# A change to a kernel

A Trainium2 kernel in Tile for eight cores. Each change is traced through the code before it is run; then its result is given, and at the end why.

## The inputs

From the reference program:

~~~python
D_MODEL = 1024
BATCH = 1
SEQ = 256
DEPTH = 1
MIX_WIDTH = D_MODEL
HEAD_DIM = 64
RWKV_WIDTH = MIX_WIDTH // 2
RWKV_HEADS = RWKV_WIDTH // HEAD_DIM
MOBA_WIDTH = MIX_WIDTH - RWKV_WIDTH
MOBA_HEADS = MOBA_WIDTH // HEAD_DIM
DECAY_LORA = 64
ICLR_LORA = 64
GATE_LORA = 128
DECAY_SCALE = math.exp(-0.5)
GN_EPS = 64e-5
MOBA_BLOCK = 256
MOBA_TOPK = 3
MOBA_Q_CHUNK = 32
MEM_LEN = 256
XATTN_HEADS = 4
XATTN_HEAD_DIM = D_MODEL // XATTN_HEADS
D_FF = 4 * D_MODEL
NORM_EPS = 1e-6
RWKV_IN = 3 * RWKV_WIDTH + DECAY_LORA + ICLR_LORA + GATE_LORA
MOBA_IN = 3 * MOBA_WIDTH
IN_WIDTH = RWKV_IN + MOBA_IN
kernel_name = "hymba_rwkv7_moba_xattn_sqrelu"
_drawn_inputs = setup_float32
def setup_float32(seed: int = 0) -> dict:
    key = jax.random.key(0)
    ks = jax.random.split(key, 26)
    L = DEPTH
    f32 = jnp.float32
    nrm = lambda k, shape, s: jax.random.normal(k, shape, f32) * s
    return {
        "x": nrm(ks[0], (BATCH, SEQ, D_MODEL), 1.0),
        "mem": nrm(ks[1], (BATCH, MEM_LEN, D_MODEL), 1.0),
        "norm_mix": 1.0 + nrm(ks[2], (L, D_MODEL), 0.02),
        "w_in": nrm(ks[3], (L, D_MODEL, IN_WIDTH), D_MODEL ** -0.5),
        "rwkv_mu": jax.random.uniform(ks[4], (L, RWKV_IN), f32),
        "rwkv_w0": jax.random.uniform(ks[5], (L, RWKV_WIDTH), f32, -3.0, 1.0),
        "rwkv_w_up": nrm(ks[6], (L, DECAY_LORA, RWKV_WIDTH), 0.1 * DECAY_LORA ** -0.5),
        "rwkv_a0": nrm(ks[7], (L, RWKV_WIDTH), 0.1),
        "rwkv_a_up": nrm(ks[8], (L, ICLR_LORA, RWKV_WIDTH), 0.1 * ICLR_LORA ** -0.5),
        "rwkv_g_up": nrm(ks[9], (L, GATE_LORA, RWKV_WIDTH), GATE_LORA ** -0.5),
        "rwkv_k_k": 0.85 + nrm(ks[10], (L, RWKV_WIDTH), 0.02),
        "rwkv_k_a": 1.0 + nrm(ks[11], (L, RWKV_WIDTH), 0.02),
        "rwkv_r_k": nrm(ks[12], (L, RWKV_HEADS, HEAD_DIM), 0.1),
        "rwkv_ln_w": 1.0 + nrm(ks[13], (L, RWKV_WIDTH), 0.02),
        "rwkv_ln_b": nrm(ks[14], (L, RWKV_WIDTH), 0.01),
        "w_mix_out": nrm(ks[15], (L, MIX_WIDTH, D_MODEL), MIX_WIDTH ** -0.5),
        "norm_xattn": 1.0 + nrm(ks[16], (L, D_MODEL), 0.02),
        "norm_mem": 1.0 + nrm(ks[17], (L, D_MODEL), 0.02),
        "w_xq": nrm(ks[18], (L, D_MODEL, D_MODEL), D_MODEL ** -0.5),
        "w_xkv": nrm(ks[19], (L, D_MODEL, 2 * D_MODEL), D_MODEL ** -0.5),
        "w_xo": nrm(ks[20], (L, D_MODEL, D_MODEL), D_MODEL ** -0.5),
        "norm_ffn": 1.0 + nrm(ks[21], (L, D_MODEL), 0.02),
        "w_ff1": nrm(ks[22], (L, D_MODEL, D_FF), D_MODEL ** -0.5),
        "w_ff2": nrm(ks[23], (L, D_FF, D_MODEL), D_FF ** -0.5),
        "norm_final": 1.0 + nrm(ks[24], (D_MODEL,), 0.02),
    }
def setup_float32(seed=0):
    import zlib
    import numpy as np
    out = dict(_drawn_inputs(seed))
    spreads = {}
    factors = {'norm_mix': 3.729,
     'rwkv_w_up': 8.0,
     'rwkv_a0': 3.055,
     'rwkv_a_up': 3.557,
     'rwkv_k_k': 200.0,
     'rwkv_k_a': 6.699,
     'rwkv_ln_w': 49.143,
     'rwkv_ln_b': 172.425,
     'norm_xattn': 8.0,
     'norm_mem': 8.0,
     'norm_ffn': 16.98,
     'norm_final': 23.547}
    for name, (base, spread) in spreads.items():
        noise = np.random.default_rng([zlib.crc32(name.encode()), seed]).standard_normal(out[name].shape)
        drawn = base * np.exp(spread * noise) if base else spread * noise
        out[name] = __import__('jax').numpy.asarray(drawn.astype(out[name].dtype))
    for name, factor in factors.items():
        out[name] = (out[name] * factor).astype(out[name].dtype)
    return out
def setup_inputs():
    return {k: jnp.asarray(v).astype(jnp.bfloat16) for k, v in setup_float32(0).items()}
~~~

## The kernel

This version passes the check below. Parts that the changes do not touch are left out, as marked.

~~~python
import math
import numpy as np
import ml_dtypes
from concourse import mybir, bass
BF = mybir.dt.bfloat16
F32 = mybir.dt.float32
ACT = mybir.ActivationFunctionType
ALU = mybir.AluOpType
AX = mybir.AxisListType
GROUPS = [list(range(8))]
EPS = 1e-6
GN_EPS = 64e-5
SDEC = 0.5 * math.exp(-0.5)
def input_shard_spec():
    a = ("core_a", "core_b", "hbm")
    return {
# ... lines 17 to 27 left out
        "w_xo": (None, ("core_a", "core_b"), None),
        "w_ff1": (None, None, a),
        "w_ff2": (None, a, None),
    }
def _consts():
# ... lines 33 to 40 left out
    obd = blk(64)
    late = [obd, 0.5 * lev(1), 0.5 * up.T, 0.5 * upi, up, upi] + [lev(l) + eye for l in range(2, 8)]
    late = np.concatenate(late, axis=1)
    t = i % 32
    g = (t[:, None] == t[None, :]).astype(np.float32)
    caus = np.where(i[None, :] <= i[:, None], 0.0, -1e30).astype(np.float32)
    r = np.arange(8)
    sel = (r[None, None, :] == 4 * r[None, :2, None] + (i // 32)[:, None, None]).astype(np.float32).reshape(128, 16)
    f = np.concatenate([g, caus, eye - obd / 64, sel], axis=1)
    bf = ml_dtypes.bfloat16
    return eye.astype(bf), eye, late.astype(bf), f
def kernel(tc, ins, outs):
    nc = tc.nc
    pid = nc.sync.partition_id()
    eye_np, eyef_np, late_np, f_np = _consts()
    c_eye = nc.inline_tensor(eye_np, name="ceye")
# ... lines 57 to 70 stand in the diff
        STT = nc.vector.scalar_tensor_tensor
        act = nc.scalar.activation
        w_in = ins["w_in"]
        mu = ins["rwkv_mu"]
        hd = pid // 2
        xt = S([128, 2, 1024], BF, "xt")
        ident = S([128, 128], BF, "ident")
        identf = S([128, 128], F32, "identf")
# ... lines 79 to 82 left out
        wh = {}
        def load_head(nm, base):
            wh[nm] = S([128, 8, 64], BF, "w_" + nm)
            nc.sync.dma_start(
                out=wh[nm][:],
                in_=w_in[0, :, bass.ds(pid * 64 + base, 64)].rearrange("(k p) n -> p k n", p=128))
        nc.sync.dma_start(out=xt[:, 0, :], in_=ins["x"][0, 0:128, :])
        nc.sync.dma_start(out=xt[:, 1, :], in_=ins["x"][0, 128:256, :])
        nc.scalar.dma_start(out=ident[:], in_=c_eye[:, :])
        nc.scalar.dma_start(out=nmix[:], in_=ins["norm_mix"][0].rearrange("(k p) -> k p", p=128))
        nc.scalar.dma_start(out=identf[:], in_=c_eyef[:, :])
        nc.sync.dma_start(
            out=prow[0:3, 0:64],
            in_=mu[0, 0:1536].rearrange("(a b) -> a b", b=512)[:, bass.ds(pid * 64, 64)])
# ... lines 97 to 104 left out
        gup = S([128, 64], BF, "gup")
        nmem = S([8, 128], BF, "nmem")
# ... lines 107 to 112 left out
        nhalf = S([128, 2], F32, "nhalf")
        nc.vector.memset(nhalf[:], -0.5)
        uT = S([128, 8, 257], BF, "uT")
# ... lines 116 to 120 left out
        rsf = S([128, 257], F32, "rsf")
# ... lines 122 to 126 left out
        nc.sync.dma_start(out=prow2[0:1, 0:64], in_=ins["rwkv_r_k"][0])
        for i, n in enumerate(("rwkv_ln_w", "rwkv_ln_b")):
            nc.sync.dma_start(out=prow2[1 + i:2 + i, 0:64], in_=ins[n][0:1, :])
        nc.sync.dma_start(out=nmem[:], in_=ins["norm_mem"][0].rearrange("(k p) -> k p", p=128))
# ... lines 131 to 137 left out
        gmat, caus, cbd = cf[:, 0:128], cf[:, 128:256], cf[:, 256:384]
        sel = cf[:, 384:400].rearrange("p (a r) -> p a r", r=8)
        obd, m_z1, m_lo, m_rb = late[:, 0, :], late[:, 1, :], late[:, 2, :], late[:, 3, :]
        m_k = late[:, 4:6, :]
        wmqk = S([128, 8, 2, 64], BF, "wmqk")
        wmv = S([128, 8, 64], BF, "wmv")
        for i in range(2):
            nc.sync.dma_start(
                out=wmqk[:, :, i, :],
                in_=w_in[0, :, bass.ds(pid * 64 + 1792 + 512 * i, 64)].rearrange("(k p) n -> p k n", p=128))
        nc.sync.dma_start(
            out=wmv[:], in_=w_in[0, :, bass.ds(pid * 64 + 2816, 64)].rearrange("(k p) n -> p k n", p=128))
        memt = S([128, 2, 1024], BF, "memt")
        nc.sync.dma_start(out=memt[:], in_=ins["mem"][0].rearrange("(b p) n -> p b n", p=128))
        wxq = S([128, 8, 256], BF, "wxq")
        nc.sync.dma_start(out=wxq[:], in_=ins["w_xq"][0].rearrange("(k p) n -> p k n", p=128))
        wmix = S([128, 8, 1024], BF, "wmix")
        for i in range(2):
# ... lines 156 to 161 stand in the diff
                out=xres[32 * j:32 * j + 32, :], in_=ins["x"][0, bass.ds(pid * 32, 32), 256 * j:256 * j + 256])
        gains = {}
        def load_gain(n):
            g = S([128, 256], BF, "g_" + n)
            src = ins[n][0] if n != "norm_final" else ins[n]
            for j in range(4):
                nc.sync.dma_start(
# ... lines 169 to 187 stand in the diff
            tc.add_manual_dep(
                d.ins, inst.ins.name,
                mybir.DependencyInfo(mybir.DependencyClass.Sync, mybir.DependencyReason.DATA), reason="dma order")
        def col(t, i):
            return t[:, i:i + 1]
# ... lines 193 to 195 left out
        def heat(n):
            pw = PX("pwarm")
            for _ in range(n):
                mm(pw[:, 0:256], lhsT=warm[:, 0:128], rhs=warm[:], start=True, stop=True)
        def powm(x, name, n):
            r = S([128, n], F32, name)
            nc.gpsimd.tensor_tensor(out=r[:], in0=x, in1=nhalf[:, 0:n], op=ALU.pow)
            return r
        heat(16)
        psn = PS("psn", BF)
        nc.tensor.transpose(psn[:, 0:8], nmix[:], ident[0:8, 0:8])
# ... lines 207 to 210 left out
        rsx = S([128, 2], F32, "rsx")
        for b in range(2):
            junk = S([128, 1024], BF, f"xjunk{b}")
            act(out=junk[:], in_=xt[:, b, :], func=ACT.Square, accum_out=ssx[:, b:b + 1])
        def x_rs(b):
            TS(out=msx[:, b:b + 1], in0=ssx[:, b:b + 1], scalar1=1.0 / 1024, scalar2=EPS, op0=ALU.mult, op1=ALU.add)
# ... lines 217 to 223 stand in the diff
            if k < 6:
                TS(out=uT[:, k, 1:257], in0=pt[:, 0:256], scalar1=col(gT, k), scalar2=None, op0=ALU.mult)
            else:
                act(out=uT[:, k, 1:257], in_=pt[:, 0:256], func=ACT.Copy, scale=col(gT, k))
# ... lines 228 to 230 left out
                x_rs(1)
        nc.gpsimd.tensor_copy(out=prow[0:9, 64:128], in_=prow[0:9, 0:64])
# ... lines 233 to 239 stand in the diff
                    mm(ps[64 * c:64 * c + 64, 0:129], lhsT=w[:, k, :], rhs=uT[:, k, 128 * c:128 * c + 129],
                       start=(k == 0), stop=(k == 7))
            return ps
        def mix_a(ps, n, rst, name):
            zs = S([128, n + 1], F32, "zs_" + name)
            TT(out=zs[:], in0=ps[:, 0:n + 1], in1=rst[:, 0:n + 1], op=ALU.mult)
            return zs
        def mix_b(zs, i, n, dt, name):
            t = S([128, n], F32, "mt_" + name)
            m = S([128, n], dt, "m_" + name)
            act(out=t[:], in_=zs[:, 1:n + 1], func=ACT.Copy, scale=col(OM, i))
            return t, m
        def mix_c(zs, tm, i, n):
            t, m = tm
            STT(out=m[:], in0=zs[:, 0:n], scalar=col(P, i), in1=t[:], op0=ALU.mult, op1=ALU.add)
            return m
        pz_k = zcp(wh["k"], "k")
        prs = PX("prs")
        for b in range(2):
            mm(prs[:, 128 * b:128 * b + 128], lhsT=rsx[:, b:b + 1].broadcast_to([128, 128]), rhs=identf[:],
               start=True, stop=True)
        psp_ = PX("pspar", BF)
        nc.tensor.transpose(psp_[:, 0:9], prow[:], ident[0:9, 0:9])
        P = S([128, 13], F32, "P")
# ... lines 264 to 267 left out
        nc.scalar.copy(out=rscp[0:64, 1:129], in_=prs[0:64, 0:128])
        nc.vector.tensor_copy(out=P[:, 0:9], in_=psp_[:, 0:9])
        nc.gpsimd.tensor_scalar(out=OM[:, 0:5], in0=P[:, 0:5], scalar1=-1.0, scalar2=1.0, op0=ALU.mult, op1=ALU.add)
        nc.gpsimd.tensor_scalar(out=HP[:, 5:9], in0=P[:, 5:9], scalar1=0.5, scalar2=None, op0=ALU.mult)
        nc.gpsimd.tensor_scalar(out=C0[:], in0=HP[:, 8:9], scalar1=-1.0, scalar2=1.0, op0=ALU.mult, op1=ALU.add)
        nc.scalar.copy(out=rsf[:, 1:257], in_=prs[:, 0:256])
        pz_wd = zcp(wl[:, :, 0:64], "wd")
        pz_ad = zcp(wl[:, :, 64:128], "ad")
# ... lines 276 to 278 left out
        mk = mix_c(zs_k, mtk, 1, 128)
        mtwd = mix_b(zs_wd, 3, 128, F32, "wd")
        zs_ad = mix_a(pz_ad, 128, rscp, "ad")
        sq = S([128, 128], BF, "sq")
# ... lines 283 to 295 stand in the diff
            x = S([128, 2], F32, name + "_x")
            TS(out=x[:], in0=p2[:, 0:2], scalar1=a, scalar2=b, op0=op0, op1=op1)
            return powm(x[:], name + "_r", 2)
# ... lines 299 to 306 stand in the diff
        twd = S([128, 128], BF, "twd")
        act(out=twd[:], in_=mwd[:], func=ACT.Tanh)
        mad = mix_c(zs_ad, mtad, 4, 128)
        psw = PS("psw")
        mm(psw[:, 0:128], lhsT=wupbd[:], rhs=twd[:], start=True, stop=True)
        psa = PS("psa")
        mm(psa[:, 0:128], lhsT=aupbd[:], rhs=mad[:], start=True, stop=True)
        th = S([128, 128], F32, "th")
        act(out=th[:], in_=psw[:, 0:128], func=ACT.Tanh, scale=0.5, bias=col(HP, 5))
        zs_r = mix_a(pz_r, 128, rscp, "r")
# ... lines 317 to 322 stand in the diff
        zs_v = mix_a(pz_v, 128, rscp, "v")
        mtr = mix_b(zs_r, 0, 128, F32, "r")
        nc.vector.tensor_tensor_scan(
            out=cs[:, 1:129], data0=ones[:], data1=th[:], initial=0.0, op0=ALU.add, op1=ALU.add)
        cb = S([128, 2], F32, "cb")
        TS(out=cb[:, 0:1], in0=cs[:, 64:65], scalar1=SDEC, scalar2=None, op0=ALU.mult)
        TS(out=cb[:, 1:2], in0=cs[:, 64:65], scalar1=-SDEC, scalar2=None, op0=ALU.mult)
# ... lines 330 to 332 left out
        act(out=EW[:], in_=cs[:], func=ACT.Exp, scale=-SDEC, bias=cb[:, 0:1])
        act(out=EWi[:], in_=cs[:, 1:129], func=ACT.Exp, scale=SDEC, bias=cb[:, 1:2])
        act(out=emid[:], in_=cs[:, 64:65], func=ACT.Exp, scale=-SDEC)
        kkn = S([128, 128], F32, "kkn")
        STT(out=kkn[:], in0=mk[:], scalar=col(P, 7), in1=inv[:, 0:128], op0=ALU.mult, op1=ALU.mult)
        b2 = S([128, 128], F32, "b2")
        STT(out=b2[:], in0=ta[:], scalar=1.0, in1=kkn[:], op0=ALU.add, op1=ALU.mult)
        ar = S([128, 2, 128], BF, "ar")
        STT(out=ar[:, 0, :], in0=kkn[:], scalar=-1.0, in1=EW[:, 0:128], op0=ALU.mult, op1=ALU.mult)
        be = S([128, 128], BF, "be")
        TT(out=be[:], in0=b2[:], in1=EWi[:], op=ALU.mult)
        ka = S([128, 128], F32, "ka")
        nc.gpsimd.tensor_scalar(out=ka[:], in0=ta[:], scalar1=col(HP, 8), scalar2=C0[:], op0=ALU.mult, op1=ALU.add)
        kp = S([128, 128], F32, "kp")
        nc.gpsimd.tensor_tensor(out=kp[:], in0=mk[:], in1=ka[:], op=ALU.mult)
        kap = S([128, 128], BF, "kap")
        nc.gpsimd.tensor_tensor(out=kap[:], in0=kp[:], in1=EWi[:], op=ALU.mult)
        mtv = mix_b(zs_v, 2, 128, F32, "v")
        mr = mix_c(zs_r, mtr, 0, 128)
        TT(out=ar[:, 1, :], in0=mr[:], in1=EW[:, 1:129], op=ALU.mult)
        Z1, M, RB, RA = [None] * 2, [None] * 2, [None] * 2, [None] * 2
        pas, pks, AKRK = [], [], []
        for c in range(2):
# ... lines 356 to 362 stand in the diff
            TT(out=z[:], in0=pas[c][:, 128:256], in1=m_z1, op=ALU.mult)
            Z1[c] = z
            m = S([128, 128], BF, f"m0_{c}")
            TT(out=m[:], in0=pas[c][:, 0:128], in1=m_lo, op=ALU.mult)
            M[c] = m
        mv = mix_c(zs_v, mtv, 2, 128)
        zs_gd = mix_a(pgd, 256, rsf, "gd")
        nc.gpsimd.tensor_copy(out=prow2[0:3, 64:128], in_=prow2[0:3, 0:64])
        psp2 = PS("pspar2", BF)
        nc.tensor.transpose(psp2[:, 0:4], prow2[:], ident[0:4, 0:4])
        nc.vector.tensor_copy(out=P[:, 9:13], in_=psp2[:, 0:4])
        nc.gpsimd.tensor_scalar(
# ... lines 375 to 388 stand in the diff
            k_ = S([128, 2, 128], BF, f"akrk_{c}")
# ... lines 390 to 396 stand in the diff
        glw = S([128, 128], F32, "glw")
# ... lines 398 to 403 stand in the diff
            for c in range(2):
                if l < 7:
                    pA = PS(f"pA{c}_{l}")
                    mm(pA[:, 0:128], lhsT=ident[:], rhs=ident[:], start=True, stop=False)
                    if l == 1:
                        mm(pA[:, 0:128], lhsT=M[c][:], rhs=ident[:], start=False, stop=False)
# ... lines 410 to 412 left out
                    nIZ[c] = S([128, 128], BF, f"iz{c}_{l + 1}")
                    TT(out=nIZ[c][:], in0=pA[:, 0:128], in1=late[:, 4 + l + 1, :], op=ALU.mult)
                if l < 6:
                    pB = PS(f"pB{c}_{l}")
                    if l == 1:
                        mm(pB[:, 0:128], lhsT=ident[:], rhs=M[c][:], start=True, stop=False)
# ... lines 419 to 421 left out
                    nM[c] = S([128, 128], BF, f"m{c}_{l}")
                    nc.scalar.copy(out=nM[c][:], in_=pB[:, 0:128])
            if l == 1:
                for c in range(2):
                    p0 = PS(f"pr{c}")
                    mm(p0[:, 0:64], lhsT=AKRK[c][:, 0, :], rhs=Vt[:, c, :], start=True, stop=True)
                    nc.scalar.copy(out=RA[c][:, 0:64], in_=p0[:, 0:64])
            for c in range(2):
                w = 64 * (c + 1)
                pC = PS(f"pC{c}_{l}")
                if l == 1:
                    mm(pC[:, 0:w], lhsT=ident[:], rhs=RA[c][:], start=True, stop=False)
# ... lines 434 to 436 left out
                nRA[c] = S([128, w], BF, f"ra{c}_{l}")
                if c == 0:
                    nc.vector.tensor_copy(out=nRA[c][:], in_=pC[:, 0:w])
# ... lines 440 to 452 stand in the diff
                nc.gpsimd.tensor_scalar(
                    out=bks[:, 1, :], in0=kap[:], scalar1=EW[:, 128:129], scalar2=None, op0=ALU.mult)
            if l == 5:
                pbk = PS("pbk", BF)
                for i in range(2):
# ... lines 458 to 463 stand in the diff
        ST = S([128, 64], BF, "ST")
        TS(out=ST[64:128, :], in0=pst[64:128, 0:64], scalar1=emid[64:128, :], scalar2=None, op0=ALU.mult)
        ph = PS("ph")
        mm(ph[64:128, 0:128], lhsT=RA[1][:, 64:128], rhs=RB[1][:], start=True, stop=True)
        HT = S([128, 128], BF, "HT")
        TT(out=HT[64:128, :], in0=ph[64:128, 0:128], in1=ar[64:128, 1, :], op=ALU.add)
        py = PS("py")
        mm(py[0:64, 0:128], lhsT=Vt[:, 0, :], rhs=AKRK[0][:, 1, :], start=True, stop=False)
        mm(py[0:64, 0:128], lhsT=RA[0][:], rhs=RB[0][:], start=False, stop=True)
# ... lines 473 to 651 stand in the diff
                yall[:], ysend[:].rearrange("p (s f) -> p s f", f=32),
                remote_sem=cc.sems[0], rearrange="R p S f -> S p R f")
            cc.wait_inc(cc.sems[0], inc, acquire=[yall[:]])
        def project(lhs, w, name):
            ps = PS("pj_" + name)
            for k in range(8):
                for j in range(4):
                    mm(ps[32 * j:32 * j + 32, 0:256], lhsT=lhs(k), rhs=w[:, k, 256 * j:256 * j + 256],
                       start=(k == 0), stop=(k == 7))
            return ps
        def mean_sq(h, name, out=None):
            junk = S([128, 256], BF, name + "_j")
            part = S([128, 1], F32, name + "_part")
            act(out=junk[:], in_=h[:], func=ACT.Square, accum_out=part[:])
            pt = PS(name + "_pt")
            mm(pt[:, 0:1], lhsT=gmat, rhs=part[:], start=True, stop=True)
            ms = None
            if out is None:
                ms = S([128, 1], F32, name + "_ms")
                out = ms[:]
            TS(out=out, in0=pt[:, 0:1], scalar1=1.0 / 1024, scalar2=EPS, op0=ALU.mult, op1=ALU.add)
            return ms
        def turned(src, name):
            pt = PS(name + "_ptr", BF)
            for hh in range(2):
                nc.tensor.transpose(pt[:, 128 * hh:128 * hh + 128], src[:, 128 * hh:128 * hh + 128], ident[:])
            return pt
        def turn(src, name, eng):
            pt = turned(src, name)
            o = S([128, 2, 4, 32], BF, name + "_T")
            nc.vector.tensor_copy(out=o[:], in_=pt[:, 0:256].rearrange("p (h j t) -> p h j t", h=2, j=4))
            return o
        def gained(h, n):
            o = S([128, 256], BF, "hg_" + n)
            TT(out=o[:], in0=h[:], in1=gains[n][:], op=ALU.mult)
# ... lines 687 to 699 stand in the diff
        hpay = S([128, 256], BF, "hpay")
        pht = turned(gained(h1, "norm_xattn"), "hT")
        ms1 = mean_sq(h1, "n1")
        nc.vector.tensor_copy(
            out=hpay[:, 0:256].rearrange("p (t j h) -> p h j t", j=4, h=2),
# ... lines 705 to 710 stand in the diff
            inc0 = cc.remote_dma_broadcast_einops(
                mall[:], ms1[:], remote_sem=cc.sems[0], repeat="R p f -> S p R f")
# ... lines 713 to 715 left out
            cc.wait_inc(cc.sems[1], inc, acquire=[hall[:]])
        msel = S([128, 2, 8], F32, "msel")
# ... lines 718 to 724 stand in the diff
        rst = powm(mst[:], "rst", 2)
        r16 = S([128, 2], F32, "r16")
# ... lines 727 to 730 left out
        for tt in range(2):
            psx = PS(f"psx{tt}")
            for k in range(8):
                mm(psx[:, 0:256], lhsT=hl(tt, k), rhs=QK[:, k, :], start=(k == 0), stop=(k == 7))
            xmx = S([128, 1], F32, f"xmx{tt}")
            nc.vector.tensor_reduce(out=xmx[:], in_=psx[:, 0:256], axis=AX.X, op=ALU.max, negate=True)
            nb = S([128, 1], F32, f"nb{tt}")
            TT(out=nb[:], in0=xmx[:], in1=r16[:, tt:tt + 1], op=ALU.mult)
            xe = S([128, 256], F32, f"xe{tt}")
            xsm = S([128, 1], F32, f"xsm{tt}")
            act(out=xe[:], in_=psx[:, 0:256], func=ACT.Exp, bias=nb[:], scale=r16[:, tt:tt + 1], accum_out=xsm[:])
            xri = S([128, 1], F32, f"xri{tt}")
            nc.vector.reciprocal(out=xri[:], in_=xsm[:])
            en = S([128, 256], BF, f"en{tt}")
            TS(out=en[:], in0=xe[:], scalar1=xri[:], scalar2=None, op0=ALU.mult)
            pe_ = turned(en, f"eT{tt}")
            nc.scalar.copy(out=eT[:, :, tt, :], in_=pe_[:, 0:256].rearrange("p (m t) -> p m t", m=2))
        xpart = S([128, 8, 128], BF, "xpart")
        for tt in range(2):
            pxo = PS(f"pxo{tt}")
            for s_ in range(4):
                for mb in range(2):
# ... lines 753 to 770 left out
        TT(out=h2[:], in0=pxs[:, 0:256], in1=h1[:], op=ALU.add)
# ... lines 772 to 774 left out
        nc.vector.reciprocal(out=rq2[:], in_=ms2[:])
# ... lines 776 to 834 left out
~~~

## The check

Each version is built for the chip and then run in the instruction-level simulator with its race detector on. The run must end, and the outputs must be finite and agree with the reference within bounds. A version can fail by a data race, a semaphore race, a deadlock, NaN or inf, wrong values, a read of memory that it has not written, or a refusal by the build. The simulator fills memory that was never written with NaN and refuses most reads of bytes that still belong to an earlier tile. Tile gives a tile its slot at its first write; tiles of one tag take their slots in the order in which the code first writes them, while other ready work may be reordered; a deadlock over slots is found when the kernel is built.

## Change 1, to the kernel above

~~~diff
--- before.py
+++ after.py
@@ -57,14 +57,16 @@
     c_eyef = nc.inline_tensor(eyef_np, name="ceyef")
     c_late = nc.inline_tensor(late_np, name="clate")
     c_f = nc.inline_tensor(f_np, name="cfp")
-    with tc.sbuf_pool(name="sb", bufs=1) as sb, tc.psum_pool(name="psp", bufs=6) as pp, \
-            tc.psum_pool(name="psq", bufs=2) as pq_:
+    with tc.sbuf_pool(name="sb", bufs=1) as sb, tc.psum_pool(name="psp", bufs=4) as pp, \
+            tc.psum_pool(name="psq", bufs=2) as pq_, tc.psum_pool(name="psm", bufs=2) as pm_:
         def S(shape, dt, name):
             return sb.tile(shape, dt, name=name)
         def PS(name, dt=F32):
             return pp.tile([128, 512 if dt == F32 else 1024], dt, name=name, tag="ps")
         def PX(name, dt=F32):
             return pq_.tile([128, 512 if dt == F32 else 1024], dt, name=name, tag="px")
+        def PM(name, dt=F32):
+            return pm_.tile([128, 512 if dt == F32 else 1024], dt, name=name, tag="pm")
         mm = nc.tensor.matmul
         TT = nc.vector.tensor_tensor
         TS = nc.vector.tensor_scalar
@@ -156,6 +158,22 @@
             nc.sync.dma_start(
                 out=wmix[64 * i:64 * i + 64, :, :],
                 in_=ins["w_mix_out"][0, 512 * i:512 * i + 512, :].rearrange("(r p) n -> p r n", p=64))
+        wxk = S([128, 8, 256], BF, "wxk")
+        wxv = S([128, 8, 256], BF, "wxv")
+        wxo = S([128, 2, 4, 128], BF, "wxo")
+        def load_kv(i, w):
+            return nc.sync.dma_start(
+                out=w[:],
+                in_=ins["w_xkv"][0, :, bass.ds(hd * 256 + 1024 * i, 256)].rearrange("(k p) n -> p k n", p=128))
+        def load_xo(d):
+            return nc.sync.dma_start(
+                out=wxo[:, d],
+                in_=ins["w_xo"][0, 128 * d:128 * d + 128, :].rearrange("p (j b c) -> p j (b c)", j=4, b=2)[
+                    :, :, bass.ds((pid % 2) * 128, 128)])
+        load_kv(0, wxk)
+        load_kv(1, wxv)
+        for d in range(2):
+            load_xo(d)
         xres = S([128, 256], BF, "xres")
         for j in range(4):
             nc.sync.dma_start(
@@ -169,19 +187,8 @@
                     out=g[32 * j:32 * j + 32, :], in_=src[256 * j:256 * j + 256].unsqueeze(0).broadcast_to([32, 256]))
             gains[n] = g
         load_gain("norm_xattn")
-        wxk = S([128, 8, 256], BF, "wxk")
-        wxv = S([128, 8, 256], BF, "wxv")
-        wxo = S([128, 2, 4, 128], BF, "wxo")
-        def load_kv(i, w):
-            return nc.sync.dma_start(
-                out=w[:],
-                in_=ins["w_xkv"][0, :, bass.ds(hd * 256 + 1024 * i, 256)].rearrange("(k p) n -> p k n", p=128))
-        def load_xo(d):
-            return nc.sync.dma_start(
-                out=wxo[:, d],
-                in_=ins["w_xo"][0, 128 * d:128 * d + 128, :].rearrange("p (j b c) -> p j (b c)", j=4, b=2)[
-                    :, :, bass.ds((pid % 2) * 128, 128)])
-        load_kv(0, wxk)
+        load_gain("norm_ffn")
+        load_gain("norm_final")
         wf1 = S([128, 8, 512], BF, "wf1")
         wf2 = S([128, 4, 1024], BF, "wf2")
         def after(d, inst):
@@ -217,7 +224,7 @@
             nc.gpsimd.tensor_tensor(out=rsx[:, b:b + 1], in0=msx[:, b:b + 1], in1=nhalf[:, 0:1], op=ALU.pow)
         pts = []
         for k in range(8):
-            pt = PS(f"x_pt{k}", BF) if k < 6 else PX(f"x_pt{k}", BF)
+            pt = (PS if k < 4 else PX if k < 6 else PM)(f"x_pt{k}", BF)
             pts.append(pt)
             for b in range(2):
                 nc.tensor.transpose(pt[:, 128 * b:128 * b + 128], xt[:, b, 128 * k:128 * k + 128], ident[:])
@@ -233,7 +240,7 @@
         nc.gpsimd.tensor_copy(out=wupbd[64:128, 64:128], in_=wupbd[0:64, 0:64])
         nc.gpsimd.tensor_copy(out=aupbd[64:128, 64:128], in_=aupbd[0:64, 0:64])
         heat(6)
-        def zcp(w, name):
+        def zcp(w, name, PS=PS):
             ps = PS("z_" + name)
             for k in range(8):
                 for c in range(2):
@@ -283,13 +290,13 @@
         act(out=sq[:], in_=mk[:], func=ACT.Square, scale=col(P, 7))
         mwd = mix_c(zs_wd, mtwd, 3, 128)
         mtad = mix_b(zs_ad, 4, 128, BF, "ad")
-        pz_r = zcp(wh["r"], "r")
-        pz_v = zcp(wh["v"], "v")
+        pz_r = zcp(wh["r"], "r", PM)
         pgd = PX("psgd")
         def gd_mm(ks):
             for k in ks:
                 mm(pgd[:, 0:257], lhsT=wl[:, k, 128:256], rhs=uT[:, k, :], start=(k == 0), stop=(k == 7))
         gd_mm(range(0, 4))
+        G = {}
         def spread2_a(src, name, a, b, op0, op1):
             p2 = PS(name + "_p2")
             mm(p2[:, 0:2], lhsT=src, rhs=obd[:, 0:128:64], start=True, stop=True)
@@ -299,8 +306,8 @@
         def spread2_b(r, name):
             pb = PS(name + "_pb")
             for c in range(2):
-                mm(pb[64 * c:64 * c + 64, 0:128], lhsT=r[:, c:c + 1].broadcast_to([128, 64]), rhs=identf[:],
-                   start=True, stop=True)
+                G["last"] = mm(pb[64 * c:64 * c + 64, 0:128], lhsT=r[:, c:c + 1].broadcast_to([128, 64]),
+                               rhs=identf[:], start=True, stop=True)
             return pb
         rkk = spread2_a(sq[:], "kk", 1e-24, 1.0, ALU.max, ALU.mult)
         gd_mm(range(4, 8))
@@ -317,6 +324,7 @@
         ta = S([128, 128], F32, "ta")
         act(out=ta[:], in_=psa[:, 0:128], func=ACT.Tanh, scale=0.5, bias=col(HP, 6))
         inv = spread2_b(rkk, "kk")
+        pz_v = zcp(wh["v"], "v", PM)
         pqk = PX("pqk")
         for k in range(8):
             mm(pqk[:, 0:256], lhsT=wmqk[:, k, :, :], rhs=uT[:, k, 1:257], start=(k == 0), stop=(k == 7))
@@ -356,7 +364,7 @@
             s = slice(64 * c, 64 * c + 64)
             pa = PS(f"pa{c}")
             mm(pa[:, 128:256], lhsT=be[s, :], rhs=ar[s, 0, :], start=True, stop=True)
-            mm(pa[:, 0:128], lhsT=ar[s, 0, :], rhs=be[s, :], start=True, stop=True)
+            i_pa = mm(pa[:, 0:128], lhsT=ar[s, 0, :], rhs=be[s, :], start=True, stop=True)
             pas.append(pa)
         for c in range(2):
             z = S([128, 128], BF, f"z1_{c}")
@@ -375,14 +383,14 @@
             out=OM[:, 12:13], in0=P[:, 12:13], scalar1=-1.0, scalar2=1.0, op0=ALU.mult, op1=ALU.add)
         mtgd = mix_b(zs_gd, 12, 256, F32, "gd")
         sched.__exit__(None, None, None)
-        psv = PS("psv")
+        psv = PX("psv")
         mm(psv[:, 0:128], lhsT=mv[:], rhs=cbd, start=True, stop=True)
         Vt = S([128, 2, 64], BF, "Vt")
-        nc.scalar.copy(out=Vt[:], in_=psv[:, 0:128].rearrange("p (a b) -> p a b", b=64))
+        i_vt = nc.scalar.copy(out=Vt[:], in_=psv[:, 0:128].rearrange("p (a b) -> p a b", b=64))
         pqb = []
         for c in range(2):
             s = slice(64 * c, 64 * c + 64)
-            pk = PS(f"pk{c}")
+            pk = PM(f"pk{c}")
             mm(pk[:, 0:256], lhsT=kap[s, :], rhs=ar[s, :, :], start=True, stop=True)
             mm(pk[:, 256:384], lhsT=be[s, :], rhs=ar[s, 1, :], start=True, stop=True)
             pks.append(pk)
@@ -390,7 +398,7 @@
             TT(out=k_[:, 0, :], in0=pk[:, 0:128], in1=m_k[:, 0, :], op=ALU.mult)
             AKRK.append(k_)
             RA[c] = S([128, 64 * (c + 1)], BF, f"rai_{c}")
-        pat = PS("pat", BF)
+        pat = PX("pat", BF)
         nc.tensor.transpose(pat[:, 0:128], ar[:, 0, :], ident[:])
         nc.scalar.copy(out=RA[1][:, 64:128], in_=pat[:, 64:128])
         gg = S([128, 128], F32, "gg")
@@ -398,6 +406,164 @@
         bg = S([128, 128], F32, "bg")
         bv = S([128, 128], F32, "bv")
         ysend = S([128, 256], BF, "ysend")
+        side = []
+        def add(fn):
+            side.append(fn)
+        def run(n=1):
+            for _ in range(n):
+                if side:
+                    side.pop(0)()
+        @add
+        def _():
+            G["bon"] = S([128, 128], BF, "bon")
+            nc.gpsimd.tensor_scalar(out=kp[:], in0=kp[:], scalar1=col(P, 9), scalar2=None, op0=ALU.mult)
+            nc.gpsimd.tensor_tensor(out=G["bon"][:], in0=mr[:], in1=kp[:], op=ALU.mult)
+        @add
+        def _():
+            mgd = mix_c(zs_gd, mtgd, 12, 256)
+            tg = S([128, 256], F32, "tg")
+            act(out=tg[:], in_=mgd[:], func=ACT.Tanh, scale=0.5)
+            G["sg"] = S([128, 256], BF, "sg")
+            nc.gpsimd.tensor_scalar(out=G["sg"][:], in0=tg[:], scalar1=0.5, scalar2=0.5, op0=ALU.mult, op1=ALU.add)
+        mq = S([64, 256], BF, "mq")
+        mkk = S([64, 256], BF, "mkk")
+        mvt = S([128, 2, 64], BF, "mvt")
+        @add
+        def _():
+            TT(out=mq[:], in0=pqk[0:64, 0:256], in1=rsf[0:64, 1:257], op=ALU.mult)
+        @add
+        def _():
+            G["pmv"] = PX("pmv")
+            for b in range(2):
+                for k in range(8):
+                    mm(G["pmv"][:, 64 * b:64 * b + 64], lhsT=uT[:, k, 1 + 128 * b:129 + 128 * b], rhs=wmv[:, k, :],
+                       start=(k == 0), stop=(k == 7))
+            TT(out=mkk[:], in0=pqk[64:128, 0:256], in1=rsf[64:128, 1:257], op=ALU.mult)
+        @add
+        def _():
+            for b in range(2):
+                act(out=mvt[:, b, :], in_=G["pmv"][:, 64 * b:64 * b + 64], func=ACT.Copy, scale=col(rsx, b))
+            G["pg"] = PX("psg")
+            for c in range(2):
+                mm(G["pg"][64 * c:64 * c + 64, 0:128], lhsT=gup[:], rhs=G["sg"][:, 128 * c:128 * c + 128],
+                   start=True, stop=True)
+            mm(G["pg"][:, 128:256], lhsT=obd, rhs=G["bon"][:], start=True, stop=True)
+        @add
+        def _():
+            act(out=glw[:], in_=G["pg"][:, 0:128], func=ACT.Copy, scale=col(P, 10))
+            nc.scalar.copy(out=gg[:], in_=G["pg"][:, 0:128])
+            TT(out=bv[:], in0=G["pg"][:, 128:256], in1=mv[:], op=ALU.mult)
+            nc.gpsimd.tensor_scalar(out=bv[:], in0=bv[:], scalar1=col(P, 11), scalar2=None, op0=ALU.add)
+            nc.gpsimd.tensor_tensor(out=bg[:], in0=bv[:], in1=gg[:], op=ALU.mult)
+        A = [dict(), dict()]
+        def att1(b):
+            w = 128 * (b + 1)
+            A[b]["ps"] = pss = PX(f"pss{b}")
+            mm(pss[:, 0:w], lhsT=mq[:, 128 * b:128 * b + 128], rhs=mkk[:, 0:w], start=True, stop=True)
+        def att2(b):
+            w = 128 * (b + 1)
+            pss = A[b]["ps"]
+            A[b]["sc"] = sc = S([128, w], F32, f"sc{b}")
+            TT(out=sc[:, w - 128:w], in0=pss[:, w - 128:w], in1=caus, op=ALU.add)
+            if b:
+                nc.scalar.copy(out=sc[:, 0:128], in_=pss[:, 0:128])
+            mx = S([128, 1], F32, f"mx{b}")
+            nc.vector.tensor_reduce(out=mx[:], in_=sc[:], axis=AX.X, op=ALU.max, negate=True)
+            A[b]["mx"] = mx8 = S([128, 1], F32, f"mx8{b}")
+            nc.gpsimd.tensor_scalar(out=mx8[:], in0=mx[:], scalar1=0.125, scalar2=None, op0=ALU.mult)
+        def att3(b):
+            w = 128 * (b + 1)
+            A[b]["pe"] = pe = S([128, w], F32, f"pe{b}")
+            A[b]["sm"] = sm = S([128, 1], F32, f"sm{b}")
+            act(out=pe[:], in_=A[b]["sc"][:], func=ACT.Exp, bias=A[b]["mx"][:], scale=0.125, accum_out=sm[:])
+            ri = S([128, 1], F32, f"ri{b}")
+            nc.vector.reciprocal(out=ri[:], in_=sm[:])
+            A[b]["pn"] = pn = S([128, w], BF, f"pn{b}")
+            TS(out=pn[:], in0=pe[:], scalar1=ri[:], scalar2=None, op0=ALU.mult)
+        def att4(b):
+            w = 128 * (b + 1)
+            ppt = PX(f"ppt{b}", BF)
+            for i in range(b + 1):
+                nc.tensor.transpose(ppt[:, 128 * i:128 * i + 128], A[b]["pn"][:, 128 * i:128 * i + 128], ident[:])
+            A[b]["pT"] = pT = S([128, w], BF, f"pT{b}")
+            nc.scalar.copy(out=pT[:], in_=ppt[:, 0:w])
+        def att5(b):
+            po = PX(f"po{b}")
+            for i in range(b + 1):
+                mm(po[64:128, 0:128], lhsT=mvt[:, i, :], rhs=A[b]["pT"][:, 128 * i:128 * i + 128],
+                   start=(i == 0), stop=(i == b))
+            nc.scalar.copy(out=ysend[64:128, 128 * b:128 * b + 128], in_=po[64:128, 0:128])
+        gM = S([128, 8], F32, "gM")
+        mT = S([128, 8, 256], BF, "mT")
+        wqT = S([128, 2, 8, 128], BF, "wqT")
+        rsmf = S([128, 256], F32, "rsmf")
+        QK = S([128, 8, 256], BF, "QK")
+        VO = S([128, 2, 512], BF, "VO")
+        KV = {"K": S([128, 2, 256], BF, "KT"), "V": S([128, 2, 256], BF, "VT")}
+        rsm = S([128, 2], F32, "rsm")
+        ssm = S([128, 2], F32, "ssm")
+        def mem_g():
+            pmn = PM("pmn", BF)
+            nc.tensor.transpose(pmn[:, 0:8], nmem[:], ident[0:8, 0:8])
+            nc.vector.tensor_copy(out=gM[:], in_=pmn[:, 0:8])
+        def mem_sq(b):
+            junk = S([128, 1024], BF, f"mjunk{b}")
+            act(out=junk[:], in_=memt[:, b, :], func=ACT.Square, accum_out=ssm[:, b:b + 1])
+            if b:
+                ms = S([128, 2], F32, "msm")
+                nc.gpsimd.tensor_scalar(
+                    out=ms[:], in0=ssm[:], scalar1=1.0 / 1024, scalar2=EPS, op0=ALU.mult, op1=ALU.add)
+                nc.gpsimd.tensor_tensor(out=rsm[:], in0=ms[:], in1=nhalf[:], op=ALU.pow)
+        def mem_t(k):
+            pt = PM(f"m_pt{k}", BF)
+            for b in range(2):
+                nc.tensor.transpose(pt[:, 128 * b:128 * b + 128], memt[:, b, 128 * k:128 * k + 128], ident[:])
+            if k % 2:
+                act(out=mT[:, k, :], in_=pt[:, 0:256], func=ACT.Copy, scale=col(gM, k))
+            else:
+                TS(out=mT[:, k, :], in0=pt[:, 0:256], scalar1=col(gM, k), scalar2=None, op0=ALU.mult)
+        def mem_rs():
+            pms = PM("pms")
+            for b in range(2):
+                mm(pms[:, 128 * b:128 * b + 128], lhsT=rsm[:, b:b + 1].broadcast_to([128, 128]), rhs=identf[:],
+                   start=True, stop=True)
+            nc.scalar.copy(out=rsmf[:], in_=pms[:, 0:256])
+        def wq_t(d):
+            pt = PM(f"wq_pt{d}", BF)
+            for k in range(8):
+                nc.tensor.transpose(pt[:, 128 * k:128 * k + 128], wxq[:, k, 128 * d:128 * d + 128], ident[:])
+            nc.vector.tensor_copy(out=wqT[:, d, 0:4, :], in_=pt[:, 0:512].rearrange("p (k f) -> p k f", k=4))
+            nc.scalar.copy(out=wqT[:, d, 4:8, :], in_=pt[:, 512:1024].rearrange("p (k f) -> p k f", k=4))
+        def kv_p(nm, d):
+            w = wxk if nm == "K" else wxv
+            pk_ = PM(f"p{nm}{d}")
+            for k in range(8):
+                mm(pk_[:, 0:256], lhsT=w[:, k, 128 * d:128 * d + 128], rhs=mT[:, k, :], start=(k == 0), stop=(k == 7))
+            TT(out=KV[nm][:, d, :], in0=pk_[:, 0:256], in1=rsmf[:], op=ALU.mult)
+        def qk_p(k2):
+            pa_ = PM(f"pQK{k2}")
+            for q in range(2):
+                for d in range(2):
+                    mm(pa_[:, 256 * q:256 * q + 256], lhsT=wqT[:, d, 2 * k2 + q, :], rhs=KV["K"][:, d, :],
+                       start=(d == 0), stop=(d == 1))
+            e = nc.scalar.copy if k2 % 2 else nc.vector.tensor_copy
+            e(out=QK[:, 2 * k2:2 * k2 + 2, :], in_=pa_[:].rearrange("p (q m) -> p q m", q=2))
+        def vo_p(mb):
+            pv_ = PM(f"pVO{mb}")
+            for d in range(2):
+                mm(pv_[:], lhsT=KV["V"][:, d, 128 * mb:128 * mb + 128], rhs=wxo[:, d].rearrange("p j c -> p (j c)"),
+                   start=(d == 0), stop=(d == 1))
+            e = nc.scalar.copy if mb else nc.vector.tensor_copy
+            e(out=VO[:, mb, :], in_=pv_[:])
+        memside = [mem_g] + [lambda k=k: mem_t(k) for k in range(8)]
+        memside += [lambda b=b: mem_sq(b) for b in range(2)]
+        memside += [lambda: wq_t(0), lambda: wq_t(1), mem_rs, lambda: kv_p("K", 0), lambda: kv_p("K", 1)]
+        memside += [lambda k=k: qk_p(k) for k in range(4)]
+        valside = [lambda: kv_p("V", 0), lambda: kv_p("V", 1), lambda: vo_p(0), lambda: vo_p(1)]
+        PLAN = {1: [lambda: run(4)], 2: [lambda: att1(1), lambda: att1(0)],
+                3: [lambda: run(1), lambda: att2(1)], 4: [lambda: run(1), lambda: att2(0), lambda: att3(1)],
+                5: [lambda: run(1), lambda: att3(0)], 6: [lambda: run(9), lambda: att4(1)],
+                7: [lambda: att4(0), lambda: att5(1), lambda: att5(0)]}
         IZ = [None] * 2
         for l in range(1, 8):
             nIZ, nM, nRA = [None] * 2, [None] * 2, [None] * 2
@@ -440,13 +606,12 @@
                 else:
                     nc.scalar.copy(out=nRA[c][:], in_=pC[:, 0:w])
             IZ, M, RA = nIZ, nM, nRA
-            if l in (2, 3):
-                c = l - 2
-                rb = S([128, 128], BF, f"rb_{c}")
-                TT(out=rb[:], in0=pks[c][:, 256:384], in1=m_rb, op=ALU.mult)
-                RB[c] = rb
-                TT(out=AKRK[c][:, 1, :], in0=pks[c][:, 128:256], in1=m_k[:, 1, :], op=ALU.mult)
             if l == 1:
+                for c in range(2):
+                    rb = S([128, 128], BF, f"rb_{c}")
+                    TT(out=rb[:], in0=pks[c][:, 256:384], in1=m_rb, op=ALU.mult)
+                    RB[c] = rb
+                    TT(out=AKRK[c][:, 1, :], in0=pks[c][:, 128:256], in1=m_k[:, 1, :], op=ALU.mult)
                 bks = S([128, 2, 128], BF, "bks")
                 nc.gpsimd.tensor_scalar(
                     out=bks[:, 0, :], in0=be[:], scalar1=EW[:, 128:129], scalar2=0.5, op0=ALU.mult, op1=ALU.mult)
@@ -458,6 +623,8 @@
                     nc.tensor.transpose(pbk[:, 128 * i:128 * i + 128], bks[:, i, :], ident[:])
                 bkt = S([128, 2, 64], BF, "bkt")
                 nc.scalar.copy(out=bkt[:], in_=pbk[:, 0:256].rearrange("p (a b) -> p a b", b=128)[:, :, 0:64])
+            for f in PLAN[l]:
+                f()
         pst = PS("pst")
         mm(pst[64:128, 0:64], lhsT=bkt[:, 1, :], rhs=Vt[:, 0, :], start=True, stop=False)
         mm(pst[64:128, 0:64], lhsT=bkt[:, 0, :], rhs=RA[0][:], start=False, stop=True)
@@ -473,179 +640,21 @@
         mm(py[64:128, 0:128], lhsT=Vt[:, 1, :], rhs=AKRK[1][:, 1, :], start=True, stop=False)
         mm(py[64:128, 0:128], lhsT=RA[1][:, 0:64], rhs=RB[1][:], start=False, stop=False)
         mm(py[64:128, 0:128], lhsT=ST[64:128, :], rhs=HT[64:128, :], start=False, stop=True)
-        side = []
-        def add(fn):
-            side.append(fn)
-        def run(n=1):
-            for _ in range(n):
-                if side:
-                    side.pop(0)()
-        G = {}
-        @add
-        def _():
-            G["bon"] = S([128, 128], BF, "bon")
-            nc.gpsimd.tensor_scalar(out=kp[:], in0=kp[:], scalar1=col(P, 9), scalar2=None, op0=ALU.mult)
-            nc.gpsimd.tensor_tensor(out=G["bon"][:], in0=mr[:], in1=kp[:], op=ALU.mult)
-        @add
-        def _():
-            mgd = mix_c(zs_gd, mtgd, 12, 256)
-            tg = S([128, 256], F32, "tg")
-            act(out=tg[:], in_=mgd[:], func=ACT.Tanh, scale=0.5)
-            G["sg"] = S([128, 256], BF, "sg")
-            nc.gpsimd.tensor_scalar(out=G["sg"][:], in0=tg[:], scalar1=0.5, scalar2=0.5, op0=ALU.mult, op1=ALU.add)
-        mq = S([64, 256], BF, "mq")
-        mkk = S([64, 256], BF, "mkk")
-        mvt = S([128, 2, 64], BF, "mvt")
-        @add
-        def _():
-            TT(out=mq[:], in0=pqk[0:64, 0:256], in1=rsf[0:64, 1:257], op=ALU.mult)
-        @add
-        def _():
-            G["pmv"] = PX("pmv")
-            for b in range(2):
-                for k in range(8):
-                    mm(G["pmv"][:, 64 * b:64 * b + 64], lhsT=uT[:, k, 1 + 128 * b:129 + 128 * b], rhs=wmv[:, k, :],
-                       start=(k == 0), stop=(k == 7))
-            TT(out=mkk[:], in0=pqk[64:128, 0:256], in1=rsf[64:128, 1:257], op=ALU.mult)
-        @add
-        def _():
-            for b in range(2):
-                act(out=mvt[:, b, :], in_=G["pmv"][:, 64 * b:64 * b + 64], func=ACT.Copy, scale=col(rsx, b))
-            G["pg"] = PX("psg")
-            for c in range(2):
-                mm(G["pg"][64 * c:64 * c + 64, 0:128], lhsT=gup[:], rhs=G["sg"][:, 128 * c:128 * c + 128],
-                   start=True, stop=True)
-            mm(G["pg"][:, 128:256], lhsT=obd, rhs=G["bon"][:], start=True, stop=True)
-        @add
-        def _():
-            act(out=glw[:], in_=G["pg"][:, 0:128], func=ACT.Copy, scale=col(P, 10))
-            nc.scalar.copy(out=gg[:], in_=G["pg"][:, 0:128])
-            TT(out=bv[:], in0=G["pg"][:, 128:256], in1=mv[:], op=ALU.mult)
-            nc.gpsimd.tensor_scalar(out=bv[:], in0=bv[:], scalar1=col(P, 11), scalar2=None, op0=ALU.add)
-            nc.gpsimd.tensor_tensor(out=bg[:], in0=bv[:], in1=gg[:], op=ALU.mult)
-        run(20)
         ysq = S([128, 128], BF, "ysq")
         act(out=ysq[:], in_=py[:, 0:128], func=ACT.Square)
         yg = S([128, 128], F32, "yg")
         TT(out=yg[:], in0=py[:, 0:128], in1=glw[:], op=ALU.mult)
         rgn = spread2_a(ysq[:], "gn", 1.0 / 64, GN_EPS, ALU.mult, ALU.add)
         yrs = spread2_b(rgn, "gn")
+        i_gn = G["last"]
         yn = S([128, 128], F32, "yn")
         TT(out=yn[:], in0=yg[:], in1=yrs[:, 0:128], op=ALU.mult)
         for c in range(2):
             s = slice(64 * c, 64 * c + 64)
             TT(out=ysend[0:64, 128 * c:128 * c + 128], in0=yn[s, :], in1=bg[s, :], op=ALU.add)
-        A = [dict(), dict()]
-        def att1(b):
-            w = 128 * (b + 1)
-            A[b]["ps"] = pss = PX(f"pss{b}")
-            mm(pss[:, 0:w], lhsT=mq[:, 128 * b:128 * b + 128], rhs=mkk[:, 0:w], start=True, stop=True)
-        def att2(b):
-            w = 128 * (b + 1)
-            pss = A[b]["ps"]
-            A[b]["sc"] = sc = S([128, w], F32, f"sc{b}")
-            TT(out=sc[:, w - 128:w], in0=pss[:, w - 128:w], in1=caus, op=ALU.add)
-            if b:
-                nc.scalar.copy(out=sc[:, 0:128], in_=pss[:, 0:128])
-            mx = S([128, 1], F32, f"mx{b}")
-            nc.vector.tensor_reduce(out=mx[:], in_=sc[:], axis=AX.X, op=ALU.max, negate=True)
-            A[b]["mx"] = mx8 = S([128, 1], F32, f"mx8{b}")
-            nc.gpsimd.tensor_scalar(out=mx8[:], in0=mx[:], scalar1=0.125, scalar2=None, op0=ALU.mult)
-        def att3(b):
-            w = 128 * (b + 1)
-            A[b]["pe"] = pe = S([128, w], F32, f"pe{b}")
-            A[b]["sm"] = sm = S([128, 1], F32, f"sm{b}")
-            act(out=pe[:], in_=A[b]["sc"][:], func=ACT.Exp, bias=A[b]["mx"][:], scale=0.125, accum_out=sm[:])
-            ri = S([128, 1], F32, f"ri{b}")
-            nc.vector.reciprocal(out=ri[:], in_=sm[:])
-            A[b]["pn"] = pn = S([128, w], BF, f"pn{b}")
-            nc.gpsimd.tensor_scalar(out=pn[:], in0=pe[:], scalar1=ri[:], scalar2=None, op0=ALU.mult)
-        def att4(b):
-            w = 128 * (b + 1)
-            ppt = PX(f"ppt{b}", BF)
-            for i in range(b + 1):
-                nc.tensor.transpose(ppt[:, 128 * i:128 * i + 128], A[b]["pn"][:, 128 * i:128 * i + 128], ident[:])
-            A[b]["pT"] = pT = S([128, w], BF, f"pT{b}")
-            nc.scalar.copy(out=pT[:], in_=ppt[:, 0:w])
-        def att5(b):
-            po = PX(f"po{b}")
-            for i in range(b + 1):
-                mm(po[64:128, 0:128], lhsT=mvt[:, i, :], rhs=A[b]["pT"][:, 128 * i:128 * i + 128],
-                   start=(i == 0), stop=(i == b))
-            nc.scalar.copy(out=ysend[64:128, 128 * b:128 * b + 128], in_=po[64:128, 0:128])
-        for f, b in ((att1, 0), (att2, 0), (att3, 0), (att1, 1), (att2, 1), (att3, 1), (att4, 0), (att5, 0), (att4, 1),
-                     (att5, 1)):
-            side.append(lambda f=f, b=b: f(b))
-        gM = S([128, 8], F32, "gM")
-        mT = S([128, 8, 256], BF, "mT")
-        wqT = S([128, 2, 8, 128], BF, "wqT")
-        rsmf = S([128, 256], F32, "rsmf")
-        QK = S([128, 8, 256], BF, "QK")
-        VO = S([128, 2, 512], BF, "VO")
-        KV = {"K": S([128, 2, 256], BF, "KT"), "V": S([128, 2, 256], BF, "VT")}
-        rsm = S([128, 2], F32, "rsm")
-        ssm = S([128, 2], F32, "ssm")
-        def mem_g():
-            pmn = PX("pmn", BF)
-            nc.tensor.transpose(pmn[:, 0:8], nmem[:], ident[0:8, 0:8])
-            nc.vector.tensor_copy(out=gM[:], in_=pmn[:, 0:8])
-        def mem_sq(b):
-            junk = S([128, 1024], BF, f"mjunk{b}")
-            act(out=junk[:], in_=memt[:, b, :], func=ACT.Square, accum_out=ssm[:, b:b + 1])
-            if b:
-                ms = S([128, 2], F32, "msm")
-                nc.gpsimd.tensor_scalar(
-                    out=ms[:], in0=ssm[:], scalar1=1.0 / 1024, scalar2=EPS, op0=ALU.mult, op1=ALU.add)
-                nc.gpsimd.tensor_tensor(out=rsm[:], in0=ms[:], in1=nhalf[:], op=ALU.pow)
-        def mem_t(k):
-            pt = PX(f"m_pt{k}", BF)
-            for b in range(2):
-                nc.tensor.transpose(pt[:, 128 * b:128 * b + 128], memt[:, b, 128 * k:128 * k + 128], ident[:])
-            if k % 2:
-                act(out=mT[:, k, :], in_=pt[:, 0:256], func=ACT.Copy, scale=col(gM, k))
-            else:
-                TS(out=mT[:, k, :], in0=pt[:, 0:256], scalar1=col(gM, k), scalar2=None, op0=ALU.mult)
-        def mem_rs():
-            pms = PX("pms")
-            for b in range(2):
-                mm(pms[:, 128 * b:128 * b + 128], lhsT=rsm[:, b:b + 1].broadcast_to([128, 128]), rhs=identf[:],
-                   start=True, stop=True)
-            nc.scalar.copy(out=rsmf[:], in_=pms[:, 0:256])
-        def wq_t(d):
-            pt = PX(f"wq_pt{d}", BF)
-            for k in range(8):
-                nc.tensor.transpose(pt[:, 128 * k:128 * k + 128], wxq[:, k, 128 * d:128 * d + 128], ident[:])
-            nc.vector.tensor_copy(out=wqT[:, d, 0:4, :], in_=pt[:, 0:512].rearrange("p (k f) -> p k f", k=4))
-            nc.scalar.copy(out=wqT[:, d, 4:8, :], in_=pt[:, 512:1024].rearrange("p (k f) -> p k f", k=4))
-        def kv_p(nm, d):
-            w = wxk if nm == "K" else wxv
-            pk_ = PX(f"p{nm}{d}")
-            for k in range(8):
-                mm(pk_[:, 0:256], lhsT=w[:, k, 128 * d:128 * d + 128], rhs=mT[:, k, :], start=(k == 0), stop=(k == 7))
-            TT(out=KV[nm][:, d, :], in0=pk_[:, 0:256], in1=rsmf[:], op=ALU.mult)
-        def qk_p(k2):
-            pa_ = PX(f"pQK{k2}")
-            for q in range(2):
-                for d in range(2):
-                    mm(pa_[:, 256 * q:256 * q + 256], lhsT=wqT[:, d, 2 * k2 + q, :], rhs=KV["K"][:, d, :],
-                       start=(d == 0), stop=(d == 1))
-            e = nc.scalar.copy if k2 % 2 else nc.vector.tensor_copy
-            e(out=QK[:, 2 * k2:2 * k2 + 2, :], in_=pa_[:].rearrange("p (q m) -> p q m", q=2))
-        def vo_p(mb):
-            pv_ = PX(f"pVO{mb}")
-            for d in range(2):
-                mm(pv_[:], lhsT=KV["V"][:, d, 128 * mb:128 * mb + 128], rhs=wxo[:, d].rearrange("p j c -> p (j c)"),
-                   start=(d == 0), stop=(d == 1))
-            e = nc.scalar.copy if mb else nc.vector.tensor_copy
-            e(out=VO[:, mb, :], in_=pv_[:])
-        memside = [mem_g] + [lambda k=k: mem_t(k) for k in range(8)]
-        memside += [lambda b=b: mem_sq(b) for b in range(2)]
-        memside += [lambda: wq_t(0), lambda: wq_t(1), mem_rs, lambda: kv_p("K", 0), lambda: kv_p("K", 1)]
-        memside += [lambda k=k: qk_p(k) for k in range(4)]
-        valside = [lambda: kv_p("V", 0), lambda: kv_p("V", 1), lambda: vo_p(0), lambda: vo_p(1)]
-        run(20)
-        for f in memside[:-6]:
-            f()
+        with tc.issue_after(i_pa.ins), tc.issue_after(i_vt.ins):
+            for f in memside[:-6]:
+                f()
         yall = S([128, 8, 32], BF, "yall")
         with tc.collective(replica_groups=GROUPS, shared_outs=[yall[:]], sems=1) as cc:
             inc = cc.remote_dma_broadcast_einops(
@@ -687,13 +696,7 @@
             return o
         flag = S([128, 2], BF, "flag")
         i_y = nc.gpsimd.tensor_copy(out=flag[:, 0:1], in_=yall[:, 0, 0:1])
-        after(load_kv(1, wxv), i_y)
-        for d in range(2):
-            after(load_xo(d), i_y)
-        load_gain("norm_ffn")
-        load_gain("norm_final")
-        for f in memside[-6:]:
-            f()
+        after(nc.sync.dma_start(out=wf1[:], in_=ins["w_ff1"][0].rearrange("(k p) n -> p k n", p=128)), i_y)
         pm = project(lambda k: yall[:, k, :], wmix, "mix")
         h1 = S([128, 256], F32, "h1")
         TT(out=h1[:], in0=pm[:, 0:256], in1=xres[:], op=ALU.add)
@@ -705,6 +708,9 @@
             in_=pht[:, 0:256].rearrange("p (h j t) -> p h j t", h=2, j=4))
         for f in valside:
             f()
+        with tc.issue_after(i_gn.ins):
+            for f in memside[-6:]:
+                f()
         hall = S([128, 8, 256], BF, "hall")
         mall = S([128, 8, 1], F32, "mall")
         with tc.collective(replica_groups=GROUPS, shared_outs=[hall[:], mall[:]], sems=2) as cc:
@@ -718,7 +724,6 @@
         i_h = nc.gpsimd.tensor_tensor(
             out=msel[:], in0=mall[:].rearrange("p r o -> p o r").broadcast_to([128, 2, 8]),
             in1=sel, op=ALU.mult)
-        after(nc.sync.dma_start(out=wf1[:], in_=ins["w_ff1"][0].rearrange("(k p) n -> p k n", p=128)), i_h)
         after(nc.sync.dma_start(out=wf2[:], in_=ins["w_ff2"][0].rearrange("(k p) n -> p k n", p=128)), i_h)
         mst = S([128, 2], F32, "mst")
         nc.vector.tensor_reduce(out=mst[:], in_=msel[:], axis=AX.X, op=ALU.add)
~~~

### Trace

1. Hunks in order.
- Pools: tag "ps" goes from 6 to 4 slots, "px" stays at 2, new tag "pm" gets 2.
- wxk, wxv, wxo loads and two gain loads move to the start, without `after`.
- x_pt0-3 go to ps, x_pt4-5 to px, x_pt6-7 to pm.
- `zcp` takes a pool; z_r and z_v go to pm, z_v is issued later; `G` is defined earlier and `G["last"]` is recorded.
- psv and pat go to px, pk0 and pk1 to pm; i_pa and i_vt are kept.
- The side, att and mem closures move above the level loop; mem tiles use pm; `pn` moves from gpsimd to `TS`; `PLAN` calls closures per level.
- The rb and AKRK[:,1] evacuations move to l == 1.
- memside[:-6] runs under `issue_after(i_pa)` and `issue_after(i_vt)`; memside[-6:] moves behind valside under `issue_after(i_gn)`; the wf1 load follows i_y.

2. PSUM space. Each tile is 512 fp32 or 1024 bf16, 2 KiB, one bank. 4 + 2 + 2 = 8. The Trainium skill page "PSUM — Partial Sum Buffer" gives 8 banks per partition, so it fits exactly, as 6 + 2 did. SBUF tile shapes are unchanged.

3. PLAN counts. `side` holds six closures: bon, sg, mq, pmv with mkk, mvt with psg, glw. l=1 `run(4)` pops four; l=3 pops mvt/psg; l=4 pops glw/gg/bv/bg; l=5 and l=6 find the list empty, and `if side:` covers that. Every closure and every att step runs once.

4. Writers before readers. att1 at l=2 reads mq and mkk, written at l=1. `G["sg"]` and `G["bon"]` are written at l=1, read at l=3. att3(1) at l=4 follows att2(1) at l=3; att3(0) at l=5 follows att2(0) at l=4; att4(1) at l=6, att4(0) and both att5 at l=7 read pn, pT and mvt written earlier. `kp` is scaled in place after `kap` has read it. glw and bg come at l=4, before `yg` and the ysend add. P columns 9 to 12 are written before the loop.

5. Tag px before the loop, in write order: pwarm, x_pt4, x_pt5, prs, pspar, pwarm of `heat(6)` near them, psgd, pqk, psv, pat. psgd is released by `zs_gd = mix_a(pgd, 256, rsf, "gd")`. pqk stays live until `TT(out=mkk[:], in0=pqk[64:128, 0:256], ...)` at l=1. So psv and pat cycle through the one other slot: psv needs psgd freed and mv; `i_vt` frees psv; pat is freed by its scalar copy. None of these releases needs a later px tile. pmv takes the slot of pat while pqk holds the other.

6. Tag px at l=1 to l=3. mq and mkk read pqk and rsf only, so pqk is released at l=1. pmv is read only by `act(out=mvt[:, b, :], in_=G["pmv"]...)`, which the code writes at l=3. l=2 writes pss1, then pss0. pss1 takes the slot of pqk. pss0 finds pmv and pss1 live. Does this close a cycle? In the written order, pss0 stands before both releasing readers: the mvt copies and att2(1) are at l=3.

7. Test of that question. The mvt copies depend on the pmv matmuls and on rsx. att2(1) depends on pss1 and `caus`. Neither depends on pss0 or on any later px tile. Tile fixes the order of first writes within a tag and may reorder other ready work, so the mvt copies run while pss0 waits, pmv is released, and pss0 gets its slot. The tag order pmv, pss1, pss0, psg, ppt1, ppt0, po1, po0 has no cycle.

8. Tag pm: x_pt6, x_pt7, z_r, z_v, pk0, pk1, pmn, m_pt0-7, wq_pt0-1, pms, pV0, pV1, pVO0, pVO1, pK0, pK1, pQK0-3. z_r is freed by `zs_r`, z_v by `zs_v`. pk0 and pk1 fill both slots and are freed at l == 1 by `rb` and `AKRK[c][:, 1, :]`, whose inputs are pk and `late`. pmn follows. The `issue_after` edges point to i_pa and i_vt, which precede pk in code and need no mem tile. `memside` has 1+8+2+5+4 = 20 entries; [:-6] ends at mem_rs, so rsmf, mT and wqT exist before kv_p. i_gn depends on py and ps slots only, and valside precedes the K tiles in tag order without needing them.

9. Tag ps with 4 slots, before the loop: x_pt0-3 fill it and are each drained into uT. z_k, z_wd, z_ad then kk_p2 make at most four. psw, psa, kk_pb follow; `kk_pb` lives until `kkn`. pa0 and pa1 need ar and be, which come after kkn and ta, so psa and kk_pb are already released. pspar2 is a third tile. Lines 276 to 278 are left out.

10. Tag ps in the loop. l=1 writes pA0_1, pB0_1, pA1_1, pB1_1, pr0, pr1, pC0_1, pC1_1. Each is one accumulation group in its own bank, drained by a TT or copy that needs no later ps tile. pA0_1 needs M[0], read from pa0. l=5 adds pbk; l=7 writes only pC. After the loop pst, ph, py, gn_p2, gn_pb: pst and ph are freed by ST and HT before py completes; py is freed by ysq and yg. The closing matmuls of pA, pB, pC are in lines left out.

11. Accumulation with pmv. b=0 writes columns 0:64 with start at k=0 and finishes at k=7 before b=1 starts; the tensor engine runs matmuls in order, and the later start clears bits, not data. Interleaved matmuls of other tiles lie in other banks.

12. Row tiles. pa0/pa1 and pk0/pk1 use partitions 0:64 and 64:128 and each has its own tile, so two live row tiles never share a bank.

13. New operands. `TS(out=pn[:], in0=pe[:], scalar1=ri[:])` is a vector op with an fp32 SBUF input, an fp32 pointer scalar, both from partition 0, and a bf16 SBUF output; `en` uses the same legal form, and Tile orders it after `reciprocal`. No gpsimd instruction gains a PSUM operand. The inner name `s` and the `PS=PS` default shadow nothing that a closure reads; `i_pa.ins` has the form used in `after`.

14. Loads. The moved DMAs depend on `hd` and `pid`, defined above; `gains` is defined before `load_gain`. wf1 is loaded once, after i_y, and wf2 after i_h. QK is written before the cross-attention loop reads it. Both halves of ysend are written before the collective.

15. Weighing. No fault is certain on any schedule. The riskiest access is the first write of pss0 with pmv and pss1 both live in two px slots; it is closed by `act(out=mvt[:, b, :], in_=G["pmv"]...)`, which depends on nothing behind pss0 and can be scheduled ahead. A slot deadlock at build is the remaining risk. The forecast is a pass.

Verdict before the run: it passes the check (chance of passing: 69 in 100).

### Result

The version passed the check.

## Why change 1 passed

A near version read memory that it had not written, or went out of bounds:

~~~text
concourse.bass_interp.WorkerFailure: Worker process crashed during simulation: 1 (exit code 1), 2 (exit code 1), 3 (exit code 1), 4 (exit code 1), 5 (exit code 1), 6 (exit code 1), 7 (exit code 1), 8 (exit code 1)
Worker 1 raised RuntimeError: Attempt to read data for sbuf tensor mkk_528 (id: 103) accessed memory that's uninitialized
(The other workers' errors are in this exception's `raised`, and on stderr.)
~~~

From that version to this one:

~~~diff
--- before.py
+++ after.py
@@ -561,5 +561,5 @@
         memside += [lambda k=k: qk_p(k) for k in range(4)]
         valside = [lambda: kv_p("V", 0), lambda: kv_p("V", 1), lambda: vo_p(0), lambda: vo_p(1)]
-        PLAN = {1: [lambda: run(2)], 2: [lambda: run(1), lambda: att1(1), lambda: att1(0)],
+        PLAN = {1: [lambda: run(4)], 2: [lambda: att1(1), lambda: att1(0)],
                 3: [lambda: run(1), lambda: att2(1)], 4: [lambda: run(1), lambda: att2(0), lambda: att3(1)],
                 5: [lambda: run(1), lambda: att3(0)], 6: [lambda: run(9), lambda: att4(1)],
~~~

The change moves the side closures into the level loop, so the place most open to a break is the count passed to `run` in `PLAN`. `side` is popped in the order bon, sg, mq, pmv with mkk, mvt with psg, glw. The only write of mkk, `TT(out=mkk[:], in0=pqk[64:128, 0:256], in1=rsf[64:128, 1:257], op=ALU.mult)`, is in the fourth closure. `1: [lambda: run(4)]` issues it at l=1, before `att1` at l=2 reads `rhs=mkk[:, 0:w]`.

The near version has `run(2)` at l=1 and `run(1)` at l=2: three closures, bon, sg and mq, before `att1(1)`. The fourth is popped only at l=3. The matmul in `att1` is then traced before any write of mkk, Tile has no writer to make it wait for, and the message names that tile: "sbuf tensor mkk_528 ... uninitialized". It does not name the reader; in the printed code only the matmul in `att1` reads mkk, both calls stand at l=2, and `att1(1)` comes first.

The rule comes from the code and the message: dependencies follow the order in which instructions are traced, so a deferred writer must be called before its reader. The price of `run(4)` is that in code order the reader of pmv comes after the first writes of pss1 and pss0, with only two px slots for the three tiles; the pass shows that the build schedules this. A run on the chip: not run.

The trace in hindsight. One detail of step 5 is wrong: `heat(6)` is printed before `zcp` and `prs`, so the second pwarm comes before prs and pspar in the px write order, not after them; the argument on slots does not change. Step 9 leaves psn, the first ps tile, out of its list. Steps 3 and 4 decided it: six closures, `run(4)` pops four at l=1, so mq and mkk are written before att1 at l=2, the order that the near version breaks. Step 15 ranked the px slots as the main risk and did not name the mkk write; the result settles that doubt of steps 6 and 7, since the build found no slot cycle. Steps 9 and 10 rested on left-out lines and said so. The claim on QK in step 14 holds on printed lines: `memside[-6:]` is called before the loop that reads `QK[:, k, :]`.

To carry over. When deferred closures are drained from a list by counts inside a loop, pop the list by hand level by level and confirm that the closure that first writes each tile is called before the first call that reads it.
